# A change to a kernel

A Trainium2 kernel in raw Bass. Each change is traced through the code before it is run; then its result is given, and at the end why.

## The inputs

From the reference program:

~~~python
D_MODEL = 1024
BATCH = 1
SEQ = 256
DEPTH = 1
LRU_WIDTH = 512
LRU_BLOCKS = 8
LRU_BD = LRU_WIDTH // LRU_BLOCKS
LRU_C = 8.0
CONV_W = 4
DIFF_HEADS = 4
DIFF_HD = 64
DIFF_QBLK = 128
SWA_HEADS = 8
SWA_KV_HEADS = 2
SWA_GROUP = SWA_HEADS // SWA_KV_HEADS
SWA_HD = 64
WINDOW = 128
SWA_BLK = WINDOW
N_BRANCHES = 3
BRANCH_WIDTH = 512
REL_BUCKETS = 32
REL_MAX_DIST = 128
N_ATTN_HEADS = DIFF_HEADS + SWA_HEADS
N_EXPERTS = 32
TOP_K = 4
D_FF = 1024
SWIGLU_LIMIT = 7.0
SWIGLU_ALPHA = 1.702
MOE_BLK = 128
NORM_EPS = 1e-6
NEG_INF = -1e30
IN_SPLITS = (LRU_WIDTH, LRU_WIDTH,
             DIFF_HEADS * 2 * DIFF_HD, DIFF_HEADS * 2 * DIFF_HD, DIFF_HEADS * 2 * DIFF_HD,
             SWA_HEADS * SWA_HD, SWA_KV_HEADS * SWA_HD, SWA_KV_HEADS * SWA_HD,
             N_BRANCHES * D_MODEL)
IN_WIDTH = sum(IN_SPLITS)
MEM_LEN = 256
SSM_WIDTH = 512
SSM_GROUP = 16
SSM_GROUPS = SSM_WIDTH // SSM_GROUP
SSM_STATE = 64
DSA_HEADS = 8
DSA_HEAD_DIM = 64
IDX_HEADS = 4
IDX_DIM = 64
def setup_inputs(seed=0):
    out = dict(first_inputs(seed))
    for name, value in second_inputs(seed + 1).items():
        if name != "x":
            out[name + "_2"] = value
    return out
def setup_inputs(seed=0):
    import zlib
    import numpy as np
    out = dict(_drawn_inputs(seed))
    spreads = {}
    factors = {'norm_mix': 3.009,
     'lru_ba': 8.0,
     'lru_bx': 8.0,
     'diff_qnorm': 3.5,
     'diff_knorm': 8.0,
     'diff_subln': 3.221,
     'swa_qnorm': 6.079,
     'swa_knorm': 4.982,
     'swa_sinks': 5.72,
     'b1': 4.225,
     'b2': 5.015,
     'g_mem_2': 8.0,
     'lam_re_2': 200.0,
     'c_re_2': 175.616,
     'g_q_2': 30.292,
     'g_k_2': 28.281,
     'g_qm_2': 8.0,
     'g_km_2': 8.0,
     'b_expert_2': 34.092,
     'lam_im_2': 64.0,
     'log_dt_2': 64.0,
     'b_re_2': 64.0,
     'b_im_2': 64.0,
     'c_im_2': 64.0,
     'w_glu_2': 4.536,
     'g_ffn_2': 6.79,
     'b_group_2': 8.0}
    for name, (base, spread) in spreads.items():
        noise = np.random.default_rng([zlib.crc32(name.encode()), seed]).standard_normal(out[name].shape)
        drawn = base * np.exp(spread * noise) if base else spread * noise
        out[name] = jnp.asarray(drawn.astype(out[name].dtype))
    for name, factor in factors.items():
        out[name] = (out[name] * factor).astype(out[name].dtype)
    return out
~~~

## The kernel

This version passes the check below. Parts that the changes do not touch are left out, as marked.

~~~python
import math
from contextlib import ExitStack
import numpy as np
import concourse.bass as bass
from concourse import mybir
ALU = mybir.AluOpType
ACT = mybir.ActivationFunctionType
F32 = mybir.dt.float32
I32 = mybir.dt.int32
AX = mybir.AxisListType.X
NSLOT = 7
SLOT = 4096
# ... lines 13 to 21 left out
ALL = (0, 1, 2, 3, 4, 5, 6, 7)
# ... lines 23 to 42 left out
class Queue:
    def __init__(self, e, sem):
        self.e, self.sem, self.n, self.met = e, sem, 0, {}
    def wait_ge(self, sem, value):
        if self.met.get(id(sem), 0) < value:
            self.e.wait_ge(sem, value)
            self.met[id(sem)] = value
    @property
    def own(self):
        self.wait_ge(self.sem, self.n)
        return self.e
    def __call__(self, ins):
        ins.then_inc(self.sem, 1)
        self.n += 1
        return self.n
    def mark(self):
        return (self.sem, self.n)
def bc(ap, axis, shape):
    return ap.unsqueeze(axis).to_broadcast(shape)
def kpn(w):
    return w.rearrange("(k p) n -> p k n", p=128)
# ... lines 64 to 72 left out
def build(nc, a, out, ctx):
# ... lines 74 to 80 stand in the diff
                 for i in range(2)]
    s_pb, s_bb = sem("s_pb"), sem("s_bb")
    ring = ctx.enter_context(nc.sbuf_tensor("ring", [128, NSLOT * SLOT], F32))
    ar = ctx.enter_context(nc.sbuf_tensor("ar", [128, 24400], F32))
    small = ctx.enter_context(nc.sbuf_tensor("small", [128, 128], F32))
    psum = ctx.enter_context(nc.psum_tensor("ps", [128, 4096], F32))
    banks = [psum[:, 512 * i:512 * i + 512] for i in range(8)]
    gd = nc.dram_tensor("bias_rows", (12, 384), F32).ap()
    pe, act, dve, pool, got, wts, slot, bank = (Marks(0) for _ in range(8))
    read = Marks((s_pe, 0))
    tables = (pe, act, dve, pool, got, wts, slot, bank, read)
    def A(off, *shape, part=None):
        n = int(np.prod(shape))
        return cut(ar[:, off:off + n] if part is None else ar[part[0]:part[1], off:off + n], shape)
    def RG_(i, off, *shape):
        n = int(np.prod(shape))
        return cut(ring[:, i * SLOT + off:i * SLOT + off + n], shape)
    def ps(*name):
        return banks[bank[name if len(name) > 1 else name[0]]]
# ... lines 100 to 102 left out
    X, XN, HT, Y, GMo, GFo, KMTo, VMo, CST, VCo, COL = (
        10832, 12880, 14928, 16976, 19024, 20048, 21072, 22096, 23120, 23760, 23888)
    XV, XNV, YV = A(X, 2, 1024), A(XN, 2, 1024), A(Y, 2, 1024)
    HV = A(HT, 8, 256)
    GM, GF = A(GMo, 1024), A(GFo, 1024)
    KMT, VM = A(KMTo, 4, 256), A(VMo, 2, 512)
# ... lines 109 to 115 stand in the diff
        o = col_at[0]
        col_at[0] += int(np.prod(shape))
        assert col_at[0] <= COL + 512
        return A(o, *shape)
    b_router, sinks, nsink, mod = cols(32), cols(8), cols(8), cols(2, 16)
    A1, A2, cc, sp, spt, halfb = cols(8), cols(8), cols(8), cols(4), cols(4), cols(8)
# ... lines 122 to 139 stand in the diff
            ("sqn", a["swa_qnorm"][0:1, :], 1), ("skn", a["swa_knorm"][0:1, :], 1)]
    for name, _, n in vecs:
        rows[name] = row_at[0]
        row_at[0] += n
    NROW = row_at[0]
    vcol = lambda name, i=0, n=1: VC[:, rows[name] + i:rows[name] + i + n]
    VR = A(0, 128)
# ... lines 147 to 153 stand in the diff
    WA, WX = A(WAXo, 4, 128), A(WAXo + 512, 4, 128)
    B2 = A(8960, 1024, part=(0, 32))
# ... lines 156 to 159 left out
    KM, KMJ = RG_(5, 2048, 2, 512), RG_(5, 3072, 2, 512)
    R, GRT = RG_(6, 0, 12, 256), RG_(6, 3072, 4, 256)
    QT, KT = A(XN, 4, 256), A(XN + 1024, 4, 256)
# ... lines 163 to 165 left out
    MEMT = A(Y, 8, 256)
# ... lines 167 to 204 left out
    MSK, RL, VAL, SCO = A(GMo + 960, 2, 256), A(8192, 4, 256), A(GMo + 1472, 256), A(GMo + 1728, 256)
# ... lines 206 to 210 left out
    E40, R40, EX = A(10160, 2, 40), A(10384, 2, 40), A(10320, 2, 32)
# ... lines 212 to 217 stand in the diff
        held, turn, count = [None] * NSLOT, {}, [0] * NSLOT
        def fetch(name, src, *shape, lane):
            k = turn.get(lane, 0)
            turn[lane] = k + 1
            i = lane[k % len(lane)]
            if held[i] is not None:
                q.wait_ge(done, pe[("free",) + held[i]])
            q.e.dma_start(RG_(i, 0, *shape), src).then_inc(sems[i], 16)
            count[i] += 16
            held[i] = tag + name
            slot[tag + name], wts[tag + name] = i, count[i]
        return fetch
# ... lines 230 to 262 stand in the diff
            fetch((name,), w_in2[:, :, c0:c0 + n], 8, n, lane=d2)
# ... lines 264 to 279 left out
        for tb in range(2):
            q.wait_ge(s_dve, dve["out", tb])
            q.e.dma_start(out[0, 128 * tb:128 * tb + 128, :], XV[:, tb, :]).then_inc(s_out, 16)
        q.wait_ge(s_out, 32)
    class Tensor:
        def __init__(self, t, sems, tag=()):
            self.t, self.sems, self.tag, self.held, self.turn = t, sems, tag, {}, {}
        def claim(self, *name, lane=ALL):
            name = name if len(name) > 1 else name[0]
            k = self.turn.get(lane, 0)
            self.turn[lane] = k + 1
            i = lane[k % len(lane)]
            if i in self.held:
                self.t.wait_ge(*read[self.held[i]])
            self.held[i] = name
            bank[name] = i
            return banks[i]
        def weights(self, *name):
            name = self.tag + name
            self.t.wait_ge(self.sems[slot[name]], wts[name])
            return slot[name]
        def free(self, *name):
            pe[("free",) + self.tag + name] = self.t.n
        def sums(self, o, pairs):
            for i, (l, r) in enumerate(pairs):
                ins = self.t.e.matmul(o, l, r, start=(i == 0), stop=(i == len(pairs) - 1))
            return self.t(ins)
# ... lines 307 to 311 left out
    def tensor(t):
# ... lines 313 to 316 left out
        tensor_past1(t)
# ... lines 318 to 390 stand in the diff
            pe[name, k] = t(ins)
    def proj_f(t, w, name):
        W = RG_(w.weights(name), 0, 8, 512)
# ... lines 394 to 397 left out
    def proj_r(t, w, name, n):
        W = RG_(w.weights(name), 0, 8, n)
        for tb in range(2):
# ... lines 401 to 403 left out
    def gate_half(t, w, blk, i):
        c, tb, half = i // 4, i // 2 % 2, i % 2
        if half == 0:
            w.claim("gate", blk, c, tb, lane=FILL)
        W = RG_(w.weights("gate", blk, c), 0, 8, 512)
        b = ps("gate", blk, c, tb)
# ... lines 410 to 426 left out
        pe["pt", blk, u] = t(ins)
# ... lines 428 to 436 stand in the diff
        t.wait_ge(s_wa, got["wa"])
# ... lines 438 to 443 left out
        proj_r(t, w, "sq", 512)
# ... lines 445 to 450 stand in the diff
        turned(t, w, "sqT", SQ, 4)
# ... lines 452 to 456 left out
        t.wait_ge(s_g, 32)
        def scores(u):
# ... lines 459 to 461 left out
            for i in range(2):
                r = slice(64 * i, 64 * i + 64)
                if u < 8:
                    q, k, bias = QT[r, n, TB(tb)], KT[r, n, 0:nk], R[:, n, 256 - nk:256]
                else:
                    q, k, bias = SQT[r, n, TB(tb)], KT2[r, n // 2, 0:nk], R[:, 4 + 2 * n + i, 256 - nk:256]
# ... lines 468 to 485 left out
        for s in range(18):
# ... lines 487 to 490 left out
                turn_p(t, w, 1, u, (0,) if u < 8 else (0, 1), u // 4 % 2 + 1)
# ... lines 492 to 497 stand in the diff
        for n in order:
            t.wait_ge(s_dve, dve["branch", blk, n])
            for h in range(2):
                W = RG_(w.weights(name, n, h), 0, 4, 512)
# ... lines 502 to 504 left out
                w.free(name, n, h)
# ... lines 506 to 514 stand in the diff
            for h in range(2):
                b = w.claim("wo", blk, tb, h)
# ... lines 517 to 522 stand in the diff
        n, met = q.n, dict(q.met)
# ... lines 524 to 527 left out
        with q.e.Else():
            q.e.wait_ge(q.sem, n)
            q.e.nop().then_inc(q.sem, q.n - n)
    def tensor_route(t, w, m, W, n, cap):
        b = w.claim("rt", m)
        t.wait_ge((s_rt, s_r2)[m - 1], got["rt", m])
        for tb in range(2):
            pe["rt", m, tb] = w.sums(b[:, 64 * tb:64 * tb + n], [(HV[:, k, TB(tb)], W[:, k, :]) for k in range(8)])
        for k in range(0, 8, 2):
            b = w.claim("rows", m, k)
            for i in range(2):
# ... lines 539 to 546 stand in the diff
    def gather(t, w, m, u, lane):
# ... lines 548 to 553 left out
        t.wait_ge(s_act, act["rows", m])
# ... lines 555 to 559 left out
    def spread(t, w, m, u, lane):
# ... lines 561 to 567 left out
        if m == 1:
# ... lines 569 to 574 stand in the diff
        tensor_route(t, w, 1, WR1, 32, 128)
        b = w.claim("ct")
        t.wait_ge(s_dve, dve["cmb", 1])
# ... lines 578 to 589 stand in the diff
        gather(t, w, 1, 0, TL1)
        for u in range(NE):
# ... lines 592 to 594 left out
            def layer1(b, n, arrive):
                W = []
# ... lines 597 to 607 left out
            def layer2(b, n, arrive):
                for s in range(4):
                    if arrive and s % 2 == 0:
                        w.weights("w2", u, s // 2)
                    W = RG_(slot["w2", u, s // 2], 0, 2, 2, 1024)
# ... lines 613 to 656 left out
    def tensor_dense2(t, w):
# ... lines 658 to 662 left out
        t.wait_ge(s_ssm, got["lam"])
# ... lines 664 to 669 left out
        for i in range(2):
# ... lines 671 to 676 left out
            t.wait_ge(s_bc, got["bc"])
# ... lines 678 to 760 left out
        W = RG_(w.weights("glu"), 0, 4, 512)
# ... lines 762 to 978 left out
        for tb in range(2):
            dve["out", tb] = v(v.own.tensor_tensor(XV[:, tb, :], XV[:, tb, :], YV[:, tb, :], ALU.add))
    def mean_root(v, ss, width, name):
        dve["ms", name] = v(v.own.tensor_scalar(ss, ss, 1.0 / width, 1e-6, ALU.mult, ALU.add))
        v.wait_ge(s_act, act["root", name])
    def scaled_rows(v, dst, src, r):
        for tb in range(2):
            n = v(v.own.tensor_scalar(dst[:, tb, :], src[:, tb, :], r[:, tb:tb + 1], None, ALU.mult))
        return n
    def features(v, name, dst, A_, B_):
        for k in range(8):
            v.wait_ge(s_pe, pe[name, k])
            b = ps(name, k)[:, 0:256]
            if B_ is None:
                n = v(v.own.tensor_scalar(dst[:, k, :], b, A_[:, k:k + 1], None, ALU.mult))
            else:
                n = v(v.own.tensor_scalar(dst[:, k, :], b, A_[:, k:k + 1], B_[:, k:k + 1], ALU.mult, ALU.add))
            read[name, k] = v.mark()
        dve[name] = n
    def turned_v(v, name, dst, n, gain, after=None):
        for c in range(n):
            v.wait_ge(s_pe, pe[name, c] if after is None else after)
# ... lines 1001 to 1007 stand in the diff
        read["gs"] = v.mark()
# ... lines 1009 to 1073 stand in the diff
        v(v.own.tensor_scalar(sp, vcol("lam", 0, 4), -1.0, 0.0, ALU.mult, ALU.max))
# ... lines 1075 to 1089 left out
    def vector_weights(v, blk, u, nk, sink):
# ... lines 1091 to 1096 left out
            n = v(v.own.tensor_scalar(p[:, i, 0:nk], p[:, i, 0:nk], st[:, 6 + i:7 + i], None, ALU.mult))
# ... lines 1098 to 1103 stand in the diff
            v(v.own.tensor_scalar(x, XR[:, c, :], vcol("conv_w", 12 + c), vcol("conv_b", c), ALU.mult, ALU.add))
# ... lines 1105 to 1111 left out
        v(v.own.scalar_tensor_tensor(out=XR, in0=XR, scalar=1.0, in1=bc(sp, 2, [128, 4, 256]),
                                     op0=ALU.add, op1=ALU.mult))
        dve["rg"] = v.n
        v(v.own.scalar_tensor_tensor(out=XC, in0=IG, scalar=1.0, in1=XC, op0=ALU.add, op1=ALU.mult))
        v.wait_ge(s_act, act["aa"])
        v(v.own.tensor_tensor(IG, AA, AA, ALU.mult))
        dve["mult"] = v(v.own.scalar_tensor_tensor(out=XR, in0=IG, scalar=1.0, in1=XR, op0=ALU.add, op1=ALU.mult))
# ... lines 1119 to 1129 left out
        mean_root(v, nrm[:, 0:52], 64.0, "qk")
# ... lines 1131 to 1136 stand in the diff
        dve["sk2"] = v(v.own.tensor_copy(SK2.rearrange("p b (k d w) -> p (b k) d w", k=2, d=2),
# ... lines 1138 to 1149 left out
                dve["branch", 1, 0] = v(v.own.tensor_tensor(XR, XR, GRT, ALU.mult))
        for s in range(18):
# ... lines 1152 to 1168 left out
            if s >= 2:
# ... lines 1170 to 1175 left out
                else:
# ... lines 1177 to 1182 stand in the diff
        v(v.own.tensor_reduce(nrm[:, 0:8], j3, AX, ALU.add))
        mean_root(v, nrm[:, 0:8], 128.0, "od")
        v(v.own.reciprocal(nrm[:, 0:8], nrm[:, 0:8]))
# ... lines 1186 to 1192 stand in the diff
                o = XV[:, tb, HALF(h)]
# ... lines 1194 to 1196 left out
    def vector_merge(v, blk, name, order, between):
        first = order[0]
        for n in order:
            for h in range(2):
                v.wait_ge(s_act, act["gate", blk, 5])
# ... lines 1202 to 1212 left out
        dve["mg", blk] = v.n
# ... lines 1214 to 1219 stand in the diff
        v(v.own.tensor_scalar(CO_, rk, float(cap), None, ALU.is_ge))
        v(v.own.tensor_tensor(CO_, CO_, CMB, ALU.mult))
        v(v.own.scalar_tensor_tensor(out=RK, in0=rk, scalar=1.0, in1=SEL, op0=ALU.add, op1=ALU.mult))
# ... lines 1223 to 1262 left out
    def vector_moe1(v):
        v.wait_ge(s_act, act["sq", "x1"])
# ... lines 1265 to 1270 stand in the diff
        v.wait_ge(s_b, got["b"])
        b = ps("rt", 1)[:, 0:128].rearrange("p (b n) -> p b n", b=2)[:, :, 0:32]
        v(v.own.tensor_tensor(E[:, :, 0:32], b, bc(b_router, 1, [128, 2, 32]), ALU.add))
        read["rt", 1] = v.mark()
        for tb in range(2):
            v(v.own.max(TOP[:, tb, :], E[:, tb, :]))
        dve["nm", 1] = v(v.own.tensor_scalar(NM, TOP[:, :, 0], -1.0, None, ALU.mult))
        v(v.own.memset(TOP[:, :, 4:8], LOW))
        for tb in range(2):
# ... lines 1280 to 1283 left out
        v(v.own.tensor_reduce(SM, CMB, AX, ALU.add))
# ... lines 1285 to 1299 stand in the diff
        dve["banks"] = dve_n
        for u in range(NE):
            for n in range(4):
                M = TM[n % 2]
# ... lines 1304 to 1328 left out
    def vector_dense2(v):
        for tb in range(2):
            v(v.own.tensor_tensor(YV[:, tb, :], YV[:, tb, :], GF, ALU.mult))
            dve["x2", tb] = v(v.own.tensor_tensor(XV[:, tb, :], XV[:, tb, :], YV[:, tb, :], ALU.add))
        v.wait_ge(s_act, act["sq", "x2"])
# ... lines 1334 to 1351 left out
        v.wait_ge(s_pos, got["pos"])
        v(v.own.tensor_copy(PR, PRI.bitcast(I32)))
        own = KD
        v(v.own.tensor_tensor(own, PR.rearrange("p (b q) -> p b q", b=2), bc(ident, 1, [128, 2, 128]), ALU.mult))
        v(v.own.tensor_reduce(POS, own, AX, ALU.add))
        for tb in range(2):
# ... lines 1358 to 1431 left out
        def index(tb):
            M = MSK[:, tb, :]
# ... lines 1434 to 1506 left out
        dve["branch", 2, 0] = v(v.own.tensor_tensor(OSS, YG, SGT, ALU.mult))
        vector_merge(v, 2, "up", (2, 1, 0), None)
        for tb in range(2):
# ... lines 1510 to 1514 left out
    def vector_moe2(v):
        v.wait_ge(s_act, act["sq", "x3"])
# ... lines 1517 to 1522 left out
        v.wait_ge(s_pe, pe["rt", 2, 1])
        v.wait_ge(s_r2, got["rt", 2])
        b = ps("rt", 2)[:, 0:128].rearrange("p (b n) -> p b n", b=2)[:, :, 0:36]
# ... lines 1526 to 1528 left out
        for tb in range(2):
            v(v.own.max(T8[:, tb, :], E16[:, tb, :]))
        dve["nm", 2] = v(v.own.tensor_scalar(NM, T8[:, :, 0], -1.0, None, ALU.mult))
        v(v.own.memset(T8[:, :, 1:8], LOW))
        for tb in range(2):
# ... lines 1534 to 1540 left out
        for tb in range(2):
            v(v.own.max(T8[:, tb, :], E40[:, tb, :]))
        v.wait_ge(s_act, act["gg"])
        dve["nm", 3] = v(v.own.tensor_scalar(NM, T8[:, :, 0], -1.0, None, ALU.mult))
        v(v.own.reciprocal(GG, GS2))
        v(v.own.memset(T8[:, :, 2:8], LOW))
        for tb in range(2):
# ... lines 1548 to 1583 left out
    def root(s, ss, name):
        s.wait_ge(s_dve, dve["ms", name])
        act["root", name] = s(s.own.activation(ss, ss, ACT.Sqrt))
    def squares(s, name, src, junk, ss):
        for tb in range(2):
            n = s(s.own.activation(junk[:, tb, :], src[:, tb, :], ACT.Square, accum_out=ss[:, tb:tb + 1]))
# ... lines 1590 to 1598 stand in the diff
               (sinks, a["swa_sinks"][0:1, :].partition_broadcast(128))]
# ... lines 1600 to 1612 stand in the diff
            for hf in range(2):
                r = slice(64 * hf, 64 * hf + 64)
# ... lines 1615 to 1641 stand in the diff
                n = s(s.own.activation(dst[:, tb, :], ps("kv", h, tb)[:, :], ACT.Copy))
# ... lines 1643 to 1649 stand in the diff
# ... lines 1650 to 1652 left out
    def scalar_gate(s, blk, g):
        c, tb = g // 2, g % 2
        s.wait_ge(s_pe, pe["gate", blk, c, tb])
        n = s(s.own.activation(GATE[c][:, tb, :], ps("gate", blk, c, tb)[:, :], ACT.Tanh, scale=0.5))
# ... lines 1657 to 1677 left out
    def scalar_mt(s, blk):
        for k in range(8):
            s.wait_ge(s_pe, pe[f"mt{blk}", k])
# ... lines 1681 to 1683 left out
    def scalar_dense1(s):
# ... lines 1685 to 1704 left out
        for tb in range(2):
# ... lines 1706 to 1714 left out
        s.wait_ge(s_g, 32)
# ... lines 1716 to 1730 left out
        for tb in range(2):
# ... lines 1732 to 1736 left out
        for dst, src in ((PRI.bitcast(I32), a["positions_2"][0:1, :].partition_broadcast(128)),
                         (GQ, a["g_q_2"][0:1, :].partition_broadcast(128)),
                         (GK, a["g_k_2"][0:1, :].partition_broadcast(128)), (INV, a["consts"][:, 1408:1440])):
            s.e.dma_start(dst, src).then_inc(s_pos, 16)
# ... lines 1741 to 1744 left out
            b = ps("rows", m, k)
# ... lines 1746 to 1770 left out
    def scalar_moe1(s):
# ... lines 1772 to 1774 left out
        for tb in range(2):
# ... lines 1776 to 1779 left out
        for u in range(NE):
            for n in range(4):
                M = TM[n % 2]
# ... lines 1783 to 1811 left out
        for tb in range(2):
# ... lines 1813 to 1824 left out
        for C, nm in ((CR, "c_re_2"), (CI, "c_im_2")):
# ... lines 1826 to 1851 left out
        for tb in range(2):
# ... lines 1853 to 1907 left out
        for tb in range(2):
# ... lines 1909 to 1915 left out
        for tb in range(2):
# ... lines 1917 to 1920 left out
        for tb in range(2):
# ... lines 1922 to 2037 left out
~~~

## The check

Each version is built for the chip and then run in the instruction-level simulator with its race detector on. The run must end, and the outputs must be finite and agree with the reference within bounds. A version can fail by a data race, a semaphore race, a deadlock, NaN or inf, wrong values, a read of memory that it has not written, or a refusal by the build. The simulator fills memory that was never written with NaN and refuses most reads of bytes that still belong to an earlier tile.

## Change 1, to the kernel above

~~~diff
--- before.py
+++ after.py
@@ -74,7 +74,8 @@
     sem = lambda name: ctx.enter_context(nc.semaphore(name))
     s_pe, s_act, s_dve, s_pool = (sem(n) for n in ("s_pe", "s_act", "s_dve", "s_pool"))
     s_w = [sem(f"s_w{i}") for i in range(NSLOT)]
-    s_x, s_c, s_vr, s_b, s_gb, s_g, s_wa = (sem(n) for n in ("s_x", "s_c", "s_vr", "s_b", "s_gb", "s_g", "s_wa"))
+    s_x, s_c, s_c2, s_cv, s_vr, s_b, s_gb, s_g, s_wa = (
+        sem(n) for n in ("s_x", "s_c", "s_c2", "s_cv", "s_vr", "s_b", "s_gb", "s_g", "s_wa"))
     s_rt, s_b1, s_b2, s_pos, s_ssm, s_bc, s_r2, s_out = (
         sem(n) for n in ("s_rt", "s_b1", "s_b2", "s_pos", "s_ssm", "s_bc", "s_r2", "s_out"))
     past_sems = [[sem(f"p{n}{i}") for n in ("pe", "act", "dve")] + [[sem(f"pw{i}_{j}") for j in range(NSLOT)]]
@@ -109,7 +110,6 @@
     ident, j8, ones, iota, upper = (A(CST + 128 * i, 128) for i in range(5))
     VC = A(VCo, 128)
     CMB, RK, CO_, CNI = A(COL, 2, 32), A(COL + 64, 2, 32), A(COL + 128, 2, 32), A(COL + 192, 32)
-    CB = A(COL, 8, 32)
     V2, WI = A(COL, 2, 64), A(COL + 128, 2, 4)
     col_at = [COL + 256]
     def cols(*shape):
@@ -122,18 +122,20 @@
     lam, g8, ssx, rx = cols(4), cols(1), cols(2), cols(2)
     ssm_, rm = cols(2), cols(2)
     POS = cols(2)
+    cg = cols(16)
+    craw, gmem = cg[:, 0:8], cg[:, 8:16]
     st_ = [small[:, 16 * i:16 * i + 16] for i in range(2)]
     nrm = small[:, 32:92]
     FLG = [small[:, 100 + 2 * i:102 + 2 * i] for i in range(2)]
     rows, row_at = {}, [0]
     r8 = lambda v: v.rearrange("(c p) -> c p", p=128)
-    vecs = [("c", r8(a["c"][0]), 8), ("b_ada0", r8(a["b_ada"][0, 0:2048]), 16),
+    vecs = [("b_ada0", r8(a["b_ada"][0, 0:2048]), 16),
             ("b_ada3", r8(a["b_ada"][0, 3072:5120]), 16), ("norm_mix", r8(a["norm_mix"][0]), 8),
             ("norm_ffn", r8(a["norm_ffn"][0]), 8),
             ("conv_w", a["conv_w"][0].rearrange("t (c p) -> (t c) p", p=128), 16),
             ("conv_b", r8(a["conv_b"][0]), 4), ("ba", r8(a["lru_ba"][0]), 4), ("bx", r8(a["lru_bx"][0]), 4),
             ("lam", r8(a["lru_lambda"][0]), 4), ("g_mix", r8(a["g_mix_2"][0]), 8),
-            ("g_mem", r8(a["g_mem_2"][0]), 8), ("g_ffn", r8(a["g_ffn_2"][0]), 8),
+            ("g_ffn", r8(a["g_ffn_2"][0]), 8),
             ("d_skip", r8(a["d_skip_2"][0]), 4), ("subln", r8(a["diff_subln"][0]), 1),
             ("g_qm", r8(a["g_qm_2"][0]), 1), ("g_km", r8(a["g_km_2"][0]), 1),
             ("dqn", a["diff_qnorm"][0:1, :], 1), ("dkn", a["diff_knorm"][0:1, :], 1),
@@ -147,7 +149,9 @@
     OH, MK, GS, REL = A(128, 384, part=(0, 32)), A(512, 384, part=(0, 12)), A(896, 384, part=(0, 12)), A(
         1280, 12, part=(0, 32))
     LAMV, LJ = A(1296, 4, 64), A(1552, 2, 64)
-    MR = [A(1680 + 128 * i, 128) for i in range(2)]
+    CGR = A(1808, 128, part=(0, 16))
+    CB = A(8704, 8, 32)
+    MR = [A(8448 + 128 * i, 128) for i in range(2)]
     GATE = [A(1024 * c, 2, 512) for c in range(6)]
     ODT, OST = A(6144, 4, 256), A(7168, 4, 256)
     WR1, SK, SV, WAXo = A(8192, 8, 32), A(9216, 2, 128), A(9472, 2, 128), 9728
@@ -212,6 +216,7 @@
     w_in, w_in2 = kpn(a["w_in"][0]), kpn(a["w_in_2"][0])
     w_ada = kpn(a["w_ada"][0])
     wkv = kpn(a["w_mem_kv_2"][0])
+    LATE = {1: (2, 1), 5: (3, 0), 9: (3, 1)}
     HALF = lambda h: slice(512 * h, 512 * h + 512)
     TB = lambda tb: slice(128 * tb, 128 * tb + 128)
     def fetcher(q, sems, done, tag=()):
@@ -230,33 +235,47 @@
     def sync(q):
         fetch = fetcher(q, s_w, s_pe)
         d1 = (0, 1, 2, 3)
-        for p in range(6):
-            if p == 2:
-                fetch(("mem",), a["mem_2"][0].rearrange("(b p) d -> p b d", p=128), 2, 1024, lane=d1)
-                for h in range(2):
-                    fetch(("kv", h), wkv[:, :, HALF(h)], 8, 512, lane=d1)
+        def ada(p, h):
+            fetch(("ada", p, h), w_ada[:, :, 1024 * p + 512 * h:1024 * p + 512 * h + 512], 8, 512, lane=d1)
+        def gate(c):
+            fetch(("gate", 1, c), w_in[:, :, 3328 + 512 * c:3840 + 512 * c], 8, 512, lane=d1)
+        def branch(n):
             for h in range(2):
-                fetch(("ada", p, h), w_ada[:, :, 1024 * p + 512 * h:1024 * p + 512 * h + 512], 8, 512, lane=d1)
+                fetch(("br", n, h), kpn(a["w_branch"][0, n])[:, :, HALF(h)], 4, 512, lane=d1)
+        fetch(("mem",), a["mem_2"][0].rearrange("(b p) d -> p b d", p=128), 2, 1024, lane=d1)
+        for h in range(2):
+            fetch(("kv", h), wkv[:, :, HALF(h)], 8, 512, lane=d1)
+        for p in range(2):
+            for h in range(2):
+                ada(p, h)
         for name, c0, n in (("xr", 0, 512), ("gr", 512, 512), ("dq", 1024, 512), ("dk", 1536, 512),
                             ("dv", 2048, 512), ("sq", 2560, 512), ("skv", 3072, 256)):
             fetch((name,), w_in[:, :, c0:c0 + n], 8, n, lane=d1)
-        for c in range(6):
-            fetch(("gate", 1, c), w_in[:, :, 3328 + 512 * c:3840 + 512 * c], 8, 512, lane=d1)
-        for n in (0, 2, 1):
-            for h in range(2):
-                fetch(("br", n, h), kpn(a["w_branch"][0, n])[:, :, HALF(h)], 4, 512, lane=d1)
+        for c, part in ((0, (2, 0)), (1, (2, 1)), (2, (3, 0)), (3, (3, 1))):
+            gate(c)
+            ada(*part)
+        gate(4)
+        gate(5)
+        branch(0)
+        branch(2)
+        ada(4, 0)
+        branch(1)
+        ada(4, 1)
         for h in range(2):
             fetch(("wo", 1, h), kpn(a["w_out"][0])[:, :, HALF(h)], 8, 512, lane=d1)
+        ada(5, 0)
+        ada(5, 1)
+        m1 = (4, 5, 6, 0, 1, 2, 3)
         q.wait_ge(s_pe, pe["br", 1, 1, 1])
         q.wait_ge(s_dve, dve["od"])
         for u in range(NE):
             w1, w2 = a["w1"][0, u], a["w2"][0, u]
             for c in range(4):
                 fetch(("w1", u, c), w1[256 * c:256 * c + 256, :].rearrange("(p r) n -> p r n", r=2), 2, 2048,
-                      lane=ALL[:7])
+                      lane=m1)
             for g in range(2):
                 fetch(("w2", u, g), w2[512 * g:512 * g + 512, :].rearrange("(s p r) n -> p s r n", s=2, r=2),
-                      2, 2, 1024, lane=ALL[:7])
+                      2, 2, 1024, lane=m1)
         sync_past1(q)
         d2 = (0, 1, 2)
         for name, c0, n in (("u", 0, 512), ("q2", 512, 512), ("kqi", 1024, 452), ("qm", 1476, 512)):
@@ -318,73 +337,60 @@
         tensor_dense2(t, w)
         tensor_moe2(t, w)
         tensor_past2(t)
+    def tensor_ada(t, w, p, h, lane=ALL):
+        W = RG_(w.weights("ada", p, h), 0, 8, 512)
+        b = w.claim("ada", p, h, lane=lane)
+        t.wait_ge(s_dve, dve["cb"])
+        for k in range(8):
+            for j in range(4):
+                ins = t.e.matmul(b[32 * j:32 * j + 32, 0:128], CB[:, k, :], W[:, k, TB(j)], start=(k == 0),
+                                 stop=(k == 7))
+        pe["ada", p, h] = t(ins)
+        w.free("ada", p, h)
+    def tensor_ada_out(t, w, p, h, lane=ALL):
+        b = w.claim("mod", p, h, lane=lane)
+        t.wait_ge(s_dve, dve["mr", p, h])
+        if p in (2, 5):
+            for j in range(4):
+                ins = t.e.matmul(b[:, TB(j)], ident[:, 32 * j:32 * j + 1].to_broadcast([128, 128]), MR[h],
+                                 start=True, stop=True)
+            pe["mod", p, h] = t(ins)
+        else:
+            pe["mod", p, h] = t(t.e.transpose(b[:, 0:128], MR[h], ident))
     def tensor_start(t, w):
         e = t.e
-        t.wait_ge(s_c, 32)
+        t.wait_ge(s_c, 16)
+        t.wait_ge(s_cv, 32)
+        b = w.claim("cg")
+        pe["cg"] = t(e.transpose(b[:, 0:16], CGR, ident[0:16, 0:16]))
+        MX = RG_(w.weights("mem"), 0, 2, 1024)
+        t.wait_ge(s_dve, dve["mn"])
+        for k in range(8):
+            b = w.claim("mt", k)
+            for tb in range(2):
+                ins = e.transpose(b[:, TB(tb)], MX[:, tb, TB(k)], ident)
+            pe["mt", k] = t(ins)
+        w.free("mem")
+        t.wait_ge(s_dve, dve["mt"])
+        for h in range(2):
+            W = RG_(w.weights("kv", h), 0, 8, 512)
+            for tb in range(2):
+                b = w.claim("kv", h, tb)
+                pe["kv", h, tb] = w.sums(b[:, :], [(MEMT[:, k, TB(tb)], W[:, k, :]) for k in range(8)])
+            w.free("kv", h)
+        t.wait_ge(s_vr, got["vr"])
+        b = w.claim("vc")
+        pe["vc"] = t(e.transpose(b[:, 0:NROW], VR[0:NROW, :], ident[0:NROW, 0:NROW]))
         t.wait_ge(s_b, got["b"])
         b = w.claim("gs")
         pe["gs"] = w.sums(b[0:12, 0:384], [(REL, OH)])
-        t.wait_ge(s_vr, got["vr"])
-        b = w.claim("vc")
-        pe["vc"] = t(e.transpose(b[:, 0:NROW], VR[0:NROW, :], ident[0:NROW, 0:NROW]))
-        def ada(p, h):
-            i = w.weights("ada", p, h)
-            W = RG_(i, 0, 8, 512)
-            b = w.claim("ada", p, h)
-            t.wait_ge(s_dve, dve["cb"])
-            for k in range(8):
-                for j in range(4):
-                    ins = e.matmul(b[32 * j:32 * j + 32, 0:128], CB[:, k, :], W[:, k, TB(j)],
-                                   start=(k == 0), stop=(k == 7))
-            pe["ada", p, h] = t(ins)
-            w.free("ada", p, h)
-        def ada_out(p, h):
-            b = w.claim("mod", p, h)
-            t.wait_ge(s_dve, dve["mr", p, h])
-            if p in (2, 5):
-                for j in range(4):
-                    ins = e.matmul(b[:, TB(j)], ident[:, 32 * j:32 * j + 1].to_broadcast([128, 128]), MR[h],
-                                   start=True, stop=True)
-                pe["mod", p, h] = t(ins)
-            else:
-                pe["mod", p, h] = t(e.transpose(b[:, 0:128], MR[h], ident))
-        def memory():
-            MX = RG_(w.weights("mem"), 0, 2, 1024)
-            t.wait_ge(s_dve, dve["mn"])
-            for k in range(8):
-                b = w.claim("mt", k)
-                for tb in range(2):
-                    ins = e.transpose(b[:, TB(tb)], MX[:, tb, TB(k)], ident)
-                pe["mt", k] = t(ins)
-            w.free("mem")
-        def memory_kv():
-            t.wait_ge(s_dve, dve["mt"])
-            for h in range(2):
-                W = RG_(w.weights("kv", h), 0, 8, 512)
-                for tb in range(2):
-                    b = w.claim("kv", h, tb)
-                    pe["kv", h, tb] = w.sums(b[:, :], [(MEMT[:, k, TB(tb)], W[:, k, :]) for k in range(8)])
-                w.free("kv", h)
-        def memory_keys():
-            t.wait_ge(s_dve, dve["km"])
-            for c in range(4):
-                b = w.claim("kmt", c)
-                for tb in range(2):
-                    ins = e.transpose(b[:, TB(tb)], KM[:, tb, TB(c)], ident)
-                pe["kmt", c] = t(ins)
-        chunks = [(p, h) for p in range(6) for h in range(2)]
+        chunks = [(p, h) for p in range(2) for h in range(2)]
         for n, (p, h) in enumerate(chunks):
-            ada(p, h)
+            tensor_ada(t, w, p, h)
             if n:
-                ada_out(*chunks[n - 1])
-            if n == 3:
-                memory()
-                memory_kv()
-            if n == 7:
-                memory_keys()
-        ada_out(*chunks[-1])
-    def tensor_features(t, w, name, src=None):
-        for k in range(8):
+                tensor_ada_out(t, w, *chunks[n - 1])
+    def tensor_features(t, w, name, src=None, ks=range(8)):
+        for k in ks:
             b = w.claim(name, k)
             for tb in range(2):
                 ins = t.e.transpose(b[:, TB(tb)], (XNV if src is None else src)[:, tb, TB(k)], ident)
@@ -428,9 +434,17 @@
     def tensor_dense1(t, w):
         e = t.e
         t.wait_ge(s_dve, dve["xn"])
-        tensor_features(t, w, "h1")
+        tensor_features(t, w, "h1", ks=range(4))
+        tensor_ada_out(t, w, 1, 1)
+        tensor_features(t, w, "h1", ks=range(4, 8))
         t.wait_ge(s_dve, dve["h1"])
         proj_f(t, w, "xr")
+        t.wait_ge(s_dve, dve["km"])
+        for c in range(4):
+            b = w.claim("kmt", c)
+            for tb in range(2):
+                ins = e.transpose(b[:, TB(tb)], KM[:, tb, TB(c)], ident)
+            pe["kmt", c] = t(ins)
         proj_f(t, w, "gr")
         proj_r(t, w, "dq", 512)
         proj_r(t, w, "dk", 512)
@@ -445,6 +459,7 @@
         proj_r(t, w, "skv", 256)
         for i in range(4):
             gate_half(t, w, 1, i)
+        tensor_ada(t, w, 2, 0)
         t.wait_ge(s_dve, dve["qkn"])
         turned(t, w, "qT", DQ, 4)
         turned(t, w, "kT", DK, 4)
@@ -492,6 +507,12 @@
             gate_half(t, w, 1, 6 + s)
             if s >= 2:
                 values(s - 2)
+            if s == 0:
+                tensor_ada_out(t, w, 2, 0, (7,))
+            if s in (1, 5, 9):
+                tensor_ada(t, w, *LATE[s], (7,))
+            if s in (2, 6, 10):
+                tensor_ada_out(t, w, *LATE[s - 1], (7,))
         tensor_merge(t, w, 1, "br", {0: XR, 1: ODT, 2: OST}, (0, 2, 1))
         tensor_out(t, w, 1)
     def tensor_merge(t, w, blk, name, srcs, order):
@@ -506,9 +527,13 @@
             if blk == 1 and n == 2:
                 t.wait_ge(s_dve, dve["od"])
                 turned(t, w, "odT", OTK, 4)
+                tensor_ada(t, w, 4, 0)
     def tensor_out(t, w, blk):
         t.wait_ge(s_dve, dve["mg", blk])
         tensor_features(t, w, f"mt{blk}", MG)
+        if blk == 1:
+            tensor_ada_out(t, w, 4, 0)
+            tensor_ada(t, w, 4, 1)
         t.wait_ge(s_act, act["mt", blk])
         W = [RG_(w.weights("wo", blk, h), 0, 8, 512) for h in range(2)]
         for tb in range(2):
@@ -517,6 +542,8 @@
                 pe["wo", blk, tb, h] = w.sums(b[:, :], [(MT[:, k, TB(tb)], W[h][:, k, :]) for k in range(8)])
                 if tb == 1:
                     w.free("wo", blk, h)
+                if blk == 1 and tb == 0 and h == 0:
+                    tensor_ada_out(t, w, 4, 1)
     TL1, TL2, HL, YL = (4, 5, 6), (3, 4, 5), (0, 1, 2), (6, 7)
     flag = lambda u: CNI.bitcast(I32)[0:1, u:u + 1]
     def either(q, u, limit, body):
@@ -539,8 +566,11 @@
                 for tb in range(2):
                     ins = t.e.transpose(b[:, TB(2 * tb + i)], HV[:, k + i, TB(tb)], ident)
             pe["rows", m, k] = t(ins)
+        if m == 1:
+            tensor_ada(t, w, 5, 1)
         t.wait_ge(s_dve, dve["sel", m])
         b = w.claim("rk", m)
+        t.wait_ge(s_c2, 16)
         w.sums(b[:, 0:32], [(upper, SEL[:, 0, :])])
         w.sums(b[:, 32:64], [(upper, SEL[:, 1, :]), (ones, SEL[:, 0, :])])
         pe["rk", m] = w.sums(b[:, 64:96], [(ones, SEL[:, 0, :]), (ones, SEL[:, 1, :])])
@@ -569,6 +599,7 @@
             either(t, u, 64, lambda: block(1))
     def tensor_moe1(t, w):
         e = t.e
+        tensor_ada(t, w, 5, 0)
         t.wait_ge(s_dve, dve["xn2"])
         tensor_features(t, w, "h2")
         t.wait_ge(s_dve, dve["h2"])
@@ -578,12 +609,14 @@
         for tb in range(2):
             ins = e.transpose(b[0:32, TB(tb)], CMB[:, tb, :], ident)
         pe["ct"] = t(ins)
+        tensor_ada_out(t, w, 5, 0)
         t.wait_ge(s_dve, dve["ct"])
         t.wait_ge(s_b2, 16)
         for tb in range(2):
             for h in range(2):
                 b = w.claim("y0", tb, h)
                 pe["y0", tb, h] = w.sums(b[:, :], [(CT[:, TB(tb)], B2[:, HALF(h)])])
+        tensor_ada_out(t, w, 5, 1)
         t.wait_ge(s_dve, dve["banks"])
         t.wait_ge(s_dve, dve["flag", 1])
         t.wait_ge(s_b1, 16)
@@ -1001,7 +1034,54 @@
             k = v(v.own.tensor_scalar(dst[:, c, :], ps(name, c)[:, 0:256], gain, None, ALU.mult))
             read[name, c] = v.mark()
         return k
+    def vector_ada(v, p, h):
+        v.wait_ge(s_pe, pe["ada", p, h])
+        dve["mr", p, h] = v(v.own.tensor_copy(MR[h], ps("ada", p, h)[:, 0:128]))
+        read["ada", p, h] = v.mark()
+    def vector_ada_out(v, p, h):
+        v.wait_ge(s_pe, pe["mod", p, h])
+        b = ps("mod", p, h)
+        if p in (2, 5):
+            v.wait_ge(s_gb, 32)
+            g = (GM if p == 2 else GF)[:, HALF(h)]
+            v(v.own.tensor_tensor(g, b[:, :], g, ALU.add))
+        else:
+            c = (p % 3) * 8 + 4 * h
+            v(v.own.tensor_tensor(mod[:, p // 3, c:c + 4], b[:, 0:128:32],
+                                  vcol("b_ada0" if p < 3 else "b_ada3", c, 4), ALU.add))
+        read["mod", p, h] = v.mark()
+    def vector_scale(v, A_, nm, p):
+        v(v.own.scalar_tensor_tensor(out=A_, in0=mod[:, p, 8:16], scalar=1.0, in1=vcol(nm, 0, 8),
+                                     op0=ALU.add, op1=ALU.mult))
     def vector_start(v):
+        v.wait_ge(s_pe, pe["cg"])
+        dve["cg"] = v(v.own.tensor_copy(cg, ps("cg")[:, 0:16]))
+        read["cg"] = v.mark()
+        v.wait_ge(s_act, act["c"])
+        v(v.own.scalar_tensor_tensor(out=cc, in0=cc, scalar=1.0, in1=craw, op0=ALU.add, op1=ALU.mult))
+        v(v.own.tensor_scalar(cc, cc, 0.5, None, ALU.mult))
+        dve["cb"] = v(v.own.tensor_copy(CB, bc(cc, 2, [128, 8, 32])))
+        MX = RG_(slot["mem",], 0, 2, 1024)
+        v.wait_ge(s_act, act["sq", "mem"])
+        mean_root(v, ssm_, 1024.0, "mem")
+        v(v.own.reciprocal(rm, ssm_))
+        dve["mn"] = scaled_rows(v, MX, MX, rm)
+        features(v, "mt", MEMT, gmem, None)
+        v.wait_ge(s_act, act["sq", "x"])
+        mean_root(v, ssx, 1024.0, "x")
+        v(v.own.reciprocal(rx, ssx))
+        dve["xn"] = scaled_rows(v, XNV, XV, rx)
+        v.wait_ge(s_act, act["kv"])
+        k3, j3 = (z.rearrange("p b (h w) -> p (b h) w", w=128) for z in (KM, KMJ))
+        ss = nrm[:, 0:8]
+        v(v.own.tensor_tensor(j3, k3, k3, ALU.mult))
+        v(v.own.tensor_reduce(ss, j3, AX, ALU.add))
+        mean_root(v, ss, 128.0, "km")
+        v(v.own.reciprocal(ss, ss))
+        dve["km"] = v(v.own.tensor_tensor(k3, k3, bc(ss, 2, [128, 8, 128]), ALU.mult))
+        v.wait_ge(s_pe, pe["vc"])
+        dve["vc"] = v(v.own.tensor_copy(VC[:, 0:NROW], ps("vc")[:, 0:NROW]))
+        read["vc"] = v.mark()
         v.wait_ge(s_b, got["b"])
         v.wait_ge(s_pe, pe["gs"])
         dve["gs"] = v(v.own.tensor_tensor(GS, ps("gs")[0:12, 0:384], MK, ALU.add))
@@ -1009,65 +1089,14 @@
         v(v.own.tensor_scalar(nsink, sinks, -1.0, None, ALU.mult))
         v(v.own.tensor_tensor(LJ, LAMV[:, 0:4:2, :], LAMV[:, 1:4:2, :], ALU.mult))
         dve["lam"] = v(v.own.tensor_reduce(lam[:, 0:2], LJ, AX, ALU.add))
-        v.wait_ge(s_pe, pe["vc"])
-        dve["vc"] = v(v.own.tensor_copy(VC[:, 0:NROW], ps("vc")[:, 0:NROW]))
-        read["vc"] = v.mark()
-        v.wait_ge(s_act, act["c"])
-        v(v.own.scalar_tensor_tensor(out=cc, in0=cc, scalar=1.0, in1=vcol("c", 0, 8), op0=ALU.add, op1=ALU.mult))
-        v(v.own.tensor_scalar(cc, cc, 0.5, None, ALU.mult))
-        dve["cb"] = v(v.own.tensor_copy(CB, bc(cc, 2, [128, 8, 32])))
-        v.wait_ge(s_act, act["sq", "x"])
-        mean_root(v, ssx, 1024.0, "x")
-        v(v.own.reciprocal(rx, ssx))
-        dve["xn"] = scaled_rows(v, XNV, XV, rx)
-        def memory_rows():
-            MX = RG_(slot["mem",], 0, 2, 1024)
-            v.wait_ge(s_act, act["sq", "mem"])
-            mean_root(v, ssm_, 1024.0, "mem")
-            v(v.own.reciprocal(rm, ssm_))
-            dve["mn"] = scaled_rows(v, MX, MX, rm)
-        def memory_keys():
-            v.wait_ge(s_act, act["kv"])
-            k3, j3 = (z.rearrange("p b (h w) -> p (b h) w", w=128) for z in (KM, KMJ))
-            ss = nrm[:, 0:8]
-            v(v.own.tensor_tensor(j3, k3, k3, ALU.mult))
-            v(v.own.tensor_reduce(ss, j3, AX, ALU.add))
-            mean_root(v, ss, 128.0, "km")
-            v(v.own.reciprocal(ss, ss))
-            dve["km"] = v(v.own.tensor_tensor(k3, k3, bc(ss, 2, [128, 8, 128]), ALU.mult))
-        def ada(p, h):
-            v.wait_ge(s_pe, pe["ada", p, h])
-            dve["mr", p, h] = v(v.own.tensor_copy(MR[h], ps("ada", p, h)[:, 0:128]))
-            read["ada", p, h] = v.mark()
-        def ada_out(p, h):
-            v.wait_ge(s_pe, pe["mod", p, h])
-            b = ps("mod", p, h)
-            if p in (2, 5):
-                v.wait_ge(s_gb, 32)
-                g = (GM if p == 2 else GF)[:, HALF(h)]
-                v(v.own.tensor_tensor(g, b[:, :], g, ALU.add))
-            else:
-                c = (p % 3) * 8 + 4 * h
-                v(v.own.tensor_tensor(mod[:, p // 3, c:c + 4], b[:, 0:128:32],
-                                      vcol("b_ada0" if p < 3 else "b_ada3", c, 4), ALU.add))
-            read["mod", p, h] = v.mark()
-        chunks = [(p, h) for p in range(6) for h in range(2)]
+        chunks = [(p, h) for p in range(2) for h in range(2)]
         for n, (p, h) in enumerate(chunks):
-            ada(p, h)
+            vector_ada(v, p, h)
             if n:
-                ada_out(*chunks[n - 1])
-            if n == 1:
-                memory_rows()
-            if n == 3:
-                features(v, "mt", MEMT, vcol("g_mem", 0, 8), None)
-            if n == 5:
-                memory_keys()
-            if n == 7:
-                turned_v(v, "kmt", KMT, 4, vcol("g_km"))
-        ada_out(*chunks[-1])
-        for A_, nm, p in ((A1, "norm_mix", 0), (A2, "norm_ffn", 1)):
-            v(v.own.scalar_tensor_tensor(out=A_, in0=mod[:, p, 8:16], scalar=1.0, in1=vcol(nm, 0, 8),
-                                         op0=ALU.add, op1=ALU.mult))
+                vector_ada_out(v, *chunks[n - 1])
+        vector_ada_out(v, *chunks[-1])
+        vector_scale(v, A1, "norm_mix", 0)
+    def vector_constants(v):
         v(v.own.tensor_scalar(halfb, vcol("ba", 0, 8), 0.5, None, ALU.mult))
         dve["halfb"] = v.n
         v.wait_ge(s_act, act["spt"])
@@ -1098,6 +1127,8 @@
         dve["p", blk, u] = n
     def vector_dense1(v):
         features(v, "h1", HV, A1, mod[:, 0, 0:8])
+        vector_constants(v)
+        turned_v(v, "kmt", KMT, 4, vcol("g_km"))
         for c in range(4):
             v.wait_ge(s_act, act["xr", c])
             x = XC[:, c, :]
@@ -1131,6 +1162,7 @@
         v(v.own.reciprocal(nrm[:, 0:52], nrm[:, 0:52]))
         v(v.own.tensor_tensor(DQK, DQK, bc(nrm[:, 0:32], 2, [128, 32, 64]), ALU.mult))
         dve["qkn"] = v(v.own.tensor_tensor(sq3, sq3, bc(nrm[:, 32:48], 2, [128, 16, 64]), ALU.mult))
+        vector_ada(v, 2, 0)
         v(v.own.tensor_tensor(sk3, sk3, bc(nrm[:, 48:52], 2, [128, 4, 64]), ALU.mult))
         turned_v(v, "qT", QT, 4, vcol("dqn"))
         turned_v(v, "kT", KT, 4, vcol("dkn"))
@@ -1177,6 +1209,12 @@
                     v(v.own.tensor_copy(OST[:, n, TB(tb)], b))
                 read["pv", 1, u] = v.mark()
             recurrence(s)
+            if s == 0:
+                vector_ada_out(v, 2, 0)
+            if s in (1, 5, 9):
+                vector_ada(v, *LATE[s])
+            if s in (2, 6, 10):
+                vector_ada_out(v, *LATE[s - 1])
         dve["branch", 1, 2] = v.n
         o3, j3 = (z.rearrange("p b (h w) -> p (b h) w", w=128) for z in (OTK, RG_(5, 2048, 2, 512)))
         v(v.own.tensor_tensor(j3, o3, o3, ALU.mult))
@@ -1186,7 +1224,12 @@
         dve["od"] = v(v.own.tensor_tensor(o3, o3, bc(nrm[:, 0:8], 2, [128, 8, 128]), ALU.mult))
         def turn_od():
             dve["branch", 1, 1] = turned_v(v, "odT", ODT, 4, g8)
+            vector_ada(v, 4, 0)
         vector_merge(v, 1, "br", (0, 2, 1), turn_od)
+        vector_ada_out(v, 4, 0)
+        vector_ada(v, 4, 1)
+        vector_ada_out(v, 4, 1)
+        vector_scale(v, A2, "norm_ffn", 1)
         for tb in range(2):
             for h in range(2):
                 v.wait_ge(s_pe, pe["wo", 1, tb, h])
@@ -1214,6 +1257,8 @@
     def vector_ranks(v, m, cap):
         v(v.own.tensor_scalar(SEL, CMB, 0.0, None, ALU.not_equal))
         dve["sel", m] = v.n
+        if m == 1:
+            vector_ada(v, 5, 1)
         v.wait_ge(s_pe, pe["rk", m])
         b = ps("rk", m)
         rk = b[:, 0:64].rearrange("p (b n) -> p b n", b=2)
@@ -1265,6 +1310,7 @@
         mean_root(v, ssx, 1024.0, "x1")
         v(v.own.reciprocal(rx, ssx))
         dve["xn2"] = scaled_rows(v, XNV, XV, rx)
+        vector_ada(v, 5, 0)
         features(v, "h2", HV, A2, mod[:, 1, 0:8])
         v(v.own.memset(E, LOW))
         v.wait_ge(s_pe, pe["rt", 1, 1])
@@ -1285,15 +1331,18 @@
         v(v.own.reciprocal(SM, SM))
         dve["cmb", 1] = v(v.own.tensor_tensor(CMB, CMB, bc(SM, 2, [128, 2, 32]), ALU.mult))
         vector_ranks(v, 1, 128)
+        v.wait_ge(s_c2, 16)
         vector_select(v, 1, 0)
         v.wait_ge(s_pe, pe["ct"])
         dve["ct"] = v(v.own.tensor_copy(CT, ps("ct")[0:32, 0:256]))
         read["ct"] = v.mark()
+        vector_ada_out(v, 5, 0)
         for tb in range(2):
             for h in range(2):
                 v.wait_ge(s_pe, pe["y0", tb, h])
                 v(v.own.tensor_copy(YV[:, tb, HALF(h)], ps("y0", tb, h)[:, :]))
                 read["y0", tb, h] = v.mark()
+        vector_ada_out(v, 5, 1)
         v.wait_ge(s_act, act["rows", 1])
         for i in (1, 2, 3):
             dve_n = v(v.own.memset(banks[i][:, :], 0.0))
@@ -1590,9 +1639,26 @@
         act["sq", name] = n
     def scalar_start(s):
         e = s.e
+        e.dma_start(CGR[0:8, :], r8(a["c"][0])).then_inc(s_cv, 16)
+        e.dma_start(CGR[8:16, :], r8(a["g_mem_2"][0])).then_inc(s_cv, 16)
+        e.dma_start(A(CST, 384), a["consts"][:, 0:384]).then_inc(s_c, 16)
         e.dma_start(XV, a["x"][0].rearrange("(b p) d -> p b d", p=128)).then_inc(s_x, 16)
-        e.dma_start(A(CST, 384), a["consts"][:, 0:384]).then_inc(s_c, 16)
-        e.dma_start(A(CST + 384, 256), a["consts"][:, 1152:1408]).then_inc(s_c, 16)
+        s.wait_ge(s_dve, dve["cg"])
+        act["c"] = s(s.own.activation(cc, craw, ACT.Tanh, scale=0.5))
+        MX = RG_(slot["mem",], 0, 2, 1024)
+        s.wait_ge(s_w[slot["mem",]], wts["mem",])
+        squares(s, "mem", MX, YV, ssm_)
+        root(s, ssm_, "mem")
+        k = 0
+        for name, src, n in vecs:
+            width = 64 if name in ("dqn", "dkn", "sqn", "skn") else 128
+            for o in range(0, 128, width):
+                e.dma_start(VR[rows[name]:rows[name] + n, o:o + width], src).then_inc(s_vr, 16)
+                k += 16
+        got["vr"] = k
+        s.wait_ge(s_x, 16)
+        squares(s, "x", XV, XNV, ssx)
+        root(s, ssx, "x")
         few = [(REL, a["rel_bias"]), (OH, a["consts"][0:32, 384:768]), (MK, a["consts"][0:12, 768:1152]),
                (b_router, a["b_router"][0:1, :].partition_broadcast(128)),
                (LAMV, a["diff_lambda"][0:1].partition_broadcast(128)),
@@ -1600,13 +1666,6 @@
         for dst, src in few:
             e.dma_start(dst, src).then_inc(s_b, 16)
         got["b"] = 16 * len(few)
-        k = 0
-        for name, src, n in vecs:
-            width = 64 if name in ("dqn", "dkn", "sqn", "skn") else 128
-            for o in range(0, 128, width):
-                e.dma_start(VR[rows[name]:rows[name] + n, o:o + width], src).then_inc(s_vr, 16)
-                k += 16
-        got["vr"] = k
         s.wait_ge(s_pool, pool["wax"])
         k = 0
         for W, nm in ((WA, "lru_wa"), (WX, "lru_wx")):
@@ -1615,27 +1674,6 @@
                 e.dma_start(W[r, :, r], a[nm][0].rearrange("(c h) i j -> h i c j", h=2)[hf]).then_inc(s_wa, 16)
                 k += 16
         got["wa"] = k
-        for i, g in ((2, GM), (5, GF)):
-            e.dma_start(g, a["b_ada"][0:1, 1024 * i:1024 * i + 1024].partition_broadcast(128)).then_inc(s_gb, 16)
-        e.dma_start(WR1, kpn(a["w_router"][0])).then_inc(s_rt, 16)
-        got["rt", 1] = 16
-        s.wait_ge(s_x, 16)
-        squares(s, "x", XV, XNV, ssx)
-        s.wait_ge(s_dve, dve["gs"])
-        e.dma_start(gd, GS).then_inc(s_g, 16)
-        s.wait_ge(s_dve, dve["vc"])
-        act["c"] = s(s.own.activation(cc, vcol("c", 0, 8), ACT.Tanh, scale=0.5))
-        s(s.own.activation(spt, vcol("lam", 0, 4), ACT.Abs))
-        s(s.own.activation(spt, spt, ACT.Exp, scale=-1.0))
-        s(s.own.activation(lam[:, 0:2], lam[:, 0:2], ACT.Exp))
-        act["spt"] = s(s.own.activation(spt, spt, ACT.Ln, bias=1.0))
-        root(s, ssx, "x")
-        s.wait_ge(s_g, 16)
-        e.dma_start(R, bass.AP(gd.tensor, 0, [[1, 128], [384, 12], [1, 256]])).then_inc(s_g, 16)
-        MX = RG_(slot["mem",], 0, 2, 1024)
-        s.wait_ge(s_w[slot["mem",]], wts["mem",])
-        squares(s, "mem", MX, YV, ssm_)
-        root(s, ssm_, "mem")
         for h, dst in ((0, KM), (1, VM)):
             for tb in range(2):
                 s.wait_ge(s_pe, pe["kv", h, tb])
@@ -1643,7 +1681,21 @@
                 read["kv", h, tb] = s.mark()
             if h == 0:
                 act["kv"] = n
-        root(s, nrm[:, 0:8], "km")
+                root(s, nrm[:, 0:8], "km")
+        s.wait_ge(s_dve, dve["vc"])
+        s(s.own.activation(spt, vcol("lam", 0, 4), ACT.Abs))
+        s(s.own.activation(spt, spt, ACT.Exp, scale=-1.0))
+        s.wait_ge(s_dve, dve["lam"])
+        s(s.own.activation(lam[:, 0:2], lam[:, 0:2], ACT.Exp))
+        act["spt"] = s(s.own.activation(spt, spt, ACT.Ln, bias=1.0))
+        e.dma_start(gd, GS).then_inc(s_g, 16)
+        for i, g in ((2, GM), (5, GF)):
+            e.dma_start(g, a["b_ada"][0:1, 1024 * i:1024 * i + 1024].partition_broadcast(128)).then_inc(s_gb, 16)
+        e.dma_start(WR1, kpn(a["w_router"][0])).then_inc(s_rt, 16)
+        got["rt", 1] = 16
+        e.dma_start(A(CST + 384, 256), a["consts"][:, 1152:1408]).then_inc(s_c2, 16)
+        s.wait_ge(s_g, 16)
+        e.dma_start(R, bass.AP(gd.tensor, 0, [[1, 128], [384, 12], [1, 256]])).then_inc(s_g, 16)
     def scalar_rows(s, name, dst, n=512):
         for tb in range(2):
             s.wait_ge(s_pe, pe[name, tb])
~~~

### Trace

1. Hunks in order.
- New semaphores `s_c2` and `s_cv`.
- `CB` moves from `COL` to ar 8704..8960. `cg` (16 columns) is new. `c` and `g_mem` leave `vecs`. `CGR` is at 1808..1936 and `MR` moves to 8448..8704.
- `LATE` is added.
- `sync`: fetch order on ring slots 0..3 changes; expert weights use `m1`.
- Tensor: `tensor_ada` and `tensor_ada_out` are hoisted, the start is reordered, chunks 2..5 are spread over dense1, the loop, merge, out and moe1, and `kmt` moves.
- Vector: the same spread, plus `vector_constants`.
- Scalar: start reordered.

2. Space. Columns from `COL + 256`: 32+8+8+32 = 80; 8+8+8+4+4+8 = 40; 4+1+2+2 = 9; 2+2; 2; then 16. The total is 151 of 256, so the assertion holds. `NROW` is 107, within 128. `MR` ends at 8704, `CB` at 8960 and `WR1` ends at 8448; `B2` begins at 8960 and `SK` at 9216. The printed tiles of this phase leave the gap clear. Lines 156 to 159 are left out and may name others.

3. New names at the start. Does anything write `CGR` before its read? `e.dma_start(CGR[0:8, :]...)` and `CGR[8:16, :]` each add 16 to `s_cv`; the tensor queue does `t.wait_ge(s_cv, 32)`, the full sum of both. The identity arrives under `s_c`, one DMA, awaited at 16. The transpose takes [16,128] with `ident[0:16, 0:16]` into `b[:, 0:16]`. The DVE copies it to `cg`; scalar waits `dve["cg"]` for Tanh; DVE waits `act["c"]` before using `cc` and `craw`. `gmem` is `cg[:, 8:16]`, written before `features`.

4. Constants split. `A(CST, 384)` brings ident, j8 and ones; iota and upper come under `s_c2`. Upper is read in `w.sums(b[:, 0:32], [(upper, ...` right after `t.wait_ge(s_c2, 16)`. Before `vector_select` the DVE has its own wait. No printed earlier reader of iota exists.

5. Do the start queues wait in a circle?
- DVE: cg, cb, mean of mem (needs scalar root), mn, mt features, ms x, xn, kv, km, vc, gs, lam, chunks.
- Scalar: Tanh, squares mem, root mem, VR DMAs, squares x, root x, few, wa, `KM` copies, root km, `VM` copies, vc, lam, R.
- PE: cg, mt, kv, vc, gs, chunks.
Root x needs ms x, which needs PE mt, which needs mn only. Kv copies need PE kv, which needs `dve["mt"]`. Root km needs ms km after `act["kv"]`. `dve["vc"]` comes after km. Every edge points backward. `lam` formerly rode on the vc wait; now `s.wait_ge(s_dve, dve["lam"])` covers the Exp and, being after gs, also the `gd` DMA.

6. Banks at the start, lane ALL: cg 0; mt 1..7,0; kv 1..4; vc 5; gs 6; ada00 7; ada01 0; mod00 1; ada10 2; mod01 3; ada11 4; mod10 5. In dense1, h1 k=0..3 take 6,7,0,1, mod11 takes 2, and h1 k=4..7 take 3,4,5,6. Could mod11 be held up by h1 reads that need A1? Bank 2 held ada10, read by `vector_ada(1,0)` earlier. Bank 6 for h1 k=7 holds h1 k=0, read by `features`, after `vector_ada_out(1,1)`. PE issued mod11 before that, so the chain moves.

7. `MR` reuse. MR[0] gets 00, 10, 20, 30, 40, 50; MR[1] gets 01, 11, 21, 31, 41, 51. Before each rewrite the DVE has executed `vector_ada_out` of the previous user, which waits `pe["mod", p, h]`. For 30 at s=5 the previous is 20, out at s=0; for 31 at s=9 it is 21, out at s=2. 50 and 51 lie in different halves. Hence no overwrite under a PE read.

8. Fetch order against consumption on four slots: mem 0, kv 1,2, ada00 3, ada01 0, ada10 1, ada11 2, xr 3, gr 0, dq 1, dk 2, dv 3, sq 0, skv 1, gate0 2, ada20 3, gate1 0, ada21 1, gate2 2, ada30 3, gate3 0, ada31 1, gate4 2, gate5 3, br0 0,1, br2 2,3, ada40 0, br1 1,2, ada41 3, wo 0,1, ada50 2, ada51 3. PE uses gate0 in halves 0..3, then ada20. Halves are 6+s, so gate1 ends at s=1 where ada21 follows, gate2 at s=5 with ada30, gate3 at s=9 with ada31. After br2 comes ada40, then br1, ada41, wo, ada50, ada51. The order is identical.

9. The loop uses bank 7. At s=0 half 6 opens a gate group and `tensor_ada_out(t, w, 2, 0, (7,))` claims bank 7 before half 7 closes it. Were that group in bank 7, PE would await its own later work. `FILL` is left out, so only this condition can be stated. On the DVE side, at s=5 it reads values(3), then `vector_ada(3,0)`; PE issues values(3), then ada30: the same order. The last, s=10, agrees too.

10. Merge. PE runs br0, br2, odT, then ada40; DVE's `turn_od` does odT, then ada40. Where `between` is called is left out; if called after n=2, all br2 banks are read first. In `tensor_out`, mod40, ada41, wo(0,0), mod41 match DVE's out, ada, out, then wo. All eight mt banks are read by scalar, so claims advance.

11. moe1. PE: ada50, h2, rt, rows, ada51, rk, ct, mod50, y0, mod51. DVE: xn2, ada50, h2, rt, sel, ada51, rk, select, ct, mod50, y0, mod51. h2 k=7 takes the bank of ada50, which DVE reads before `features`. `banks` memsets 1..3 come after mod51 and `act["rows", 1]`; PE waits `dve["banks"]`. `CB` no longer shares bytes with `CMB`, so ada51 may still read it after `CMB` is written.

12. `m1` puts the first expert weights in slots 4, 5 and 6, no longer behind the release of `wo`. What protects residents there? The queue first fetches ada51 into slot 3, waiting for ada41's release, which follows the mt transposes, plus `pe["br", 1, 1, 1]` and `dve["od"]`. So R, GRT, KM and the branch sources are finished. `MT` is still read by wo afterwards; its address is left out, so nothing is charged. Slots 0..3 await their held names.

13. `KM` now lives until kmt after the xr projection. PE waits `dve["km"]`, and KMT is written by `turned_v` after `vector_constants` has VC. The destination of the scalar xr copy is left out; no printed line writes KM's half of slot 5 in between.

14. Late GM and GF: `s_gb` is awaited at 32 before the add; GM is complete at s=2, ahead of wo; GF is complete before `vector_dense2`. `A2` is scaled after mod41, ahead of h2. Mod slices for p=3, 4 land at 0..16.

15. Weighing. No printed line shows a cycle, an uncovered read or an overlap. The riskiest new access is the early fill of slots 4..6, closed for the printed tenants by ada51's wait for ada41's release; bank 7 inside an open gate group comes second. The forecast is a pass, with doubt resting on the unprinted addresses and lanes.

Verdict before the run: it passes the check (chance of passing: 71 in 100).

### Result

The version passed the check. It also gave the right result on a Trainium2 chip.

## Why change 1 passed

A near version failed with a data race:

~~~text
RaceCondition: Single-core race (core 0)
WRITE(ar) without proper synchronization with prior op READ(ar) which is PE instruction #1011, but this WRITE is only synchronized with PE instructions through #1007.
Prior Instruction I-2341 :  PE Matmult out=[dt.float32@ps_set+393216:[[4096, 32], [1, 128]]] in=[dt.float32@ring_set+12672:[[28672, 128], [1, 128]], dt.float32@ar_set+23888:[[24400, 128], [1, 32]]] start_tensor_calc=True stop_tensor_calc=False tile_size=(128, 32) tile_position=(0, 96) 
[cut]
~~~

From that version to this one:

~~~diff
--- before.py
+++ after.py
@@ -111,5 +111,4 @@
     VC = A(VCo, 128)
     CMB, RK, CO_, CNI = A(COL, 2, 32), A(COL + 64, 2, 32), A(COL + 128, 2, 32), A(COL + 192, 32)
-    CB = A(COL, 8, 32)
     V2, WI = A(COL, 2, 64), A(COL + 128, 2, 4)
     col_at = [COL + 256]
@@ -151,5 +150,6 @@
         1280, 12, part=(0, 32))
     LAMV, LJ = A(1296, 4, 64), A(1552, 2, 64)
-    CGR = A(8704, 128, part=(0, 16))
+    CGR = A(1808, 128, part=(0, 16))
+    CB = A(8704, 8, 32)
     MR = [A(8448 + 128 * i, 128) for i in range(2)]
     GATE = [A(1024 * c, 2, 512) for c in range(6)]
~~~

The move of `CB` decides it. The last `CB` reader, `tensor_ada(t, w, 5, 1)`, is issued before `t.wait_ge(s_dve, dve["sel", m])`. Vector waits for `pe["ada", 5, 1]` only in `vector_ada(v, 5, 1)`, after its write `dve["cmb", 1]` to `CMB`. Nothing orders that write after those matmuls. Only separate bytes protect them: `CB = A(8704, 8, 32)` against `CMB` at `COL`.

In the near version `CB = A(COL, 8, 32)` covered 23888..24144, the bytes of `CMB`, `RK`, `CO_` and `CNI`. The message's read is `ar_set+23888`, 32 wide: `CB[:, 0, :]`. `ring_set+12672` is 3·4096+384, slot 3, `TB(3)`, k=0; `tile_position=(0, 96)` is j=3, into bank 0. Slot 3 fits `ada(5, 1)`; `ada(0, 0)`, `ada(2, 0)`, `ada(3, 0)` and `ada(4, 1)` used it too, but Vector waits for all four before any printed write to `CMB`. The message names no writer; likely it is a write to `CMB`, some of whose lines are left out.

`CGR`, which held 8704 there, moved to 1808; its only printed reader, `pe["cg"]`, is awaited before `CB` is written, so that move is not what removes the race. The deciding rule, that a write needs order after another engine's read of the same bytes, comes from the message; the architecture page also calls unsynchronised concurrent access a real hazard. The near version on a chip: not run.

The trace in hindsight. Step 11 decided it: "`CB` no longer shares bytes with `CMB`, so ada51 may still read it after `CMB` is written", which is the near version's fault. Step 15 nevertheless ranked the early fill of slots 4 to 6 as riskiest.

One loose step: step 5 says PE mt "needs mn only". `w.weights("mem")` also makes it await the memory rows, and the claim for k=7 takes bank 0 and awaits `read["cg"]`; both are met before `dve["mn"]`, so the order still has no cycle.

Steps 2, 9, 10, 12 and 13 rested partly on left-out lines: other ar tenants, `FILL`, the place where `between` is called, the address of `MT`, the xr destination. The pass settles bank 7, slots 4 to 6 and these addresses for this build.

To carry over. When work is deferred past the point where its operand's bytes had a second use, compare the operand's address range with every tile written before the next wait on that work, as with `CB` and `CMB` here.
